# A change to a kernel

A Trainium2 kernel in Tile. Each change is traced through the code before it is run; then its result is given, and at the end why.

## The inputs

From the reference program:

~~~python
D_MODEL = 1024
BATCH = 1
SEQ = 2048
DEPTH = 1
DEC_BATCH = 1
DEC_SEQ = 32
PAST_LEN = 1024
CHUNK = 64
SB_HEADS = 8
SB_HEAD_DIM = 64
SB_WIDTH = SB_HEADS * SB_HEAD_DIM
SB_BLOCK = 128
RW_HEADS = 8
RW_HEAD_DIM = 64
RW_WIDTH = RW_HEADS * RW_HEAD_DIM
DECAY_LORA = 64
AAA_LORA = 64
GATE_LORA = 160
RW_SHIFT_WIDTH = 3 * RW_WIDTH + DECAY_LORA + AAA_LORA + GATE_LORA
PROJ_WIDTH = 3 * SB_WIDTH + RW_SHIFT_WIDTH
FFN_HIDDEN = -(-8 * D_MODEL // (3 * 256)) * 256
RMS_EPS = 1e-6
GN_EPS = 64e-5
DECAY_SCALE = math.exp(-0.5)
kernel_name = 'hybrid_stickbreak_rwkv7_stream_step'
_drawn_inputs = setup_inputs
def setup_inputs(seed: int = 0) -> dict:
    key = jax.random.key(seed)
    ks = jax.random.split(key, 26)
    nrm = lambda i, shape, scale: scale * jax.random.normal(ks[i], shape, jnp.float32)
    L = DEPTH
    return {
        'x_prompt': nrm(0, (BATCH, SEQ, D_MODEL), 1.0),
        'x_sample': nrm(1, (DEC_BATCH, DEC_SEQ, D_MODEL), 1.0),
        'cache_k': nrm(2, (L, DEC_BATCH, PAST_LEN, SB_HEADS, SB_HEAD_DIM), 1.0),
        'cache_v': nrm(3, (L, DEC_BATCH, PAST_LEN, SB_HEADS, SB_HEAD_DIM), 1.0),
        'state_wkv': nrm(4, (L, DEC_BATCH, RW_HEADS, RW_HEAD_DIM, RW_HEAD_DIM), 0.3),
        'state_shift': nrm(5, (L, DEC_BATCH, 1, RW_SHIFT_WIDTH), 1.0),
        'norm_mix_g': 1.0 + nrm(6, (L, D_MODEL), 0.02),
        'w_in': nrm(7, (L, D_MODEL, PROJ_WIDTH), D_MODEL ** -0.5),
        'mu_shift': jax.random.uniform(ks[8], (L, RW_SHIFT_WIDTH), jnp.float32),
        'w0': nrm(9, (L, RW_WIDTH), 0.5),
        'w_decay_up': nrm(10, (L, DECAY_LORA, RW_WIDTH), 0.1 * DECAY_LORA ** -0.5),
        'a0': nrm(11, (L, RW_WIDTH), 0.1),
        'w_aaa_up': nrm(12, (L, AAA_LORA, RW_WIDTH), 0.1 * AAA_LORA ** -0.5),
        'w_gate_up': nrm(13, (L, GATE_LORA, RW_WIDTH), GATE_LORA ** -0.5),
        'k_k': 0.85 + nrm(14, (L, RW_WIDTH), 0.02),
        'k_a': 1.0 + nrm(15, (L, RW_WIDTH), 0.02),
        'r_k': nrm(16, (L, RW_HEADS, RW_HEAD_DIM), 0.1),
        'ln_x_w': 1.0 + nrm(17, (L, RW_WIDTH), 0.02),
        'ln_x_b': nrm(18, (L, RW_WIDTH), 0.02),
        'w_out': nrm(19, (L, D_MODEL, D_MODEL), D_MODEL ** -0.5),
        'norm_ffn_g': 1.0 + nrm(20, (L, D_MODEL), 0.02),
        'w_gate': nrm(21, (L, D_MODEL, FFN_HIDDEN), D_MODEL ** -0.5),
        'w_up': nrm(22, (L, D_MODEL, FFN_HIDDEN), D_MODEL ** -0.5),
        'w_down': nrm(23, (L, FFN_HIDDEN, D_MODEL), FFN_HIDDEN ** -0.5),
        'norm_final_g': 1.0 + nrm(24, (D_MODEL,), 0.02),
    }
def setup_inputs(seed=0):
    import zlib
    import numpy as np
    out = dict(_drawn_inputs(seed))
    spreads = {}
    factors = {'w_decay_up': 5.176,
     'k_k': 64.0,
     'k_a': 2.72,
     'ln_x_w': 8.0,
     'ln_x_b': 8.0,
     'norm_ffn_g': 4.481,
     'norm_final_g': 8.138,
     'cache_k': 3.085}
    for name, (base, spread) in spreads.items():
        noise = np.random.default_rng([zlib.crc32(name.encode()), seed]).standard_normal(out[name].shape)
        drawn = base * np.exp(spread * noise) if base else spread * noise
        out[name] = jnp.asarray(drawn.astype(out[name].dtype))
    for name, factor in factors.items():
        out[name] = (out[name] * factor).astype(out[name].dtype)
    return out
~~~

## The kernel

This version passes the check below. Parts that the changes do not touch are left out, as marked.

~~~python
import math
from contextlib import ExitStack, contextmanager
import concourse.bass as bass
import concourse.tile as tile
from concourse import mybir
from concourse.masks import make_identity
from concourse._compat import with_exitstack
F32 = mybir.dt.float32
F32R = mybir.dt.float32r
AF = mybir.ActivationFunctionType
ALU = mybir.AluOpType
AX = mybir.AxisListType
PSUM = bass.MemoryType.PSUM
DRAM = bass.MemoryType.DRAM
P = 128
D = 1024
KT = D // P
# ... lines 18 to 21 left out
H = 8
# ... lines 23 to 27 left out
CH = 64
NCH = TP // CH
MX = 768
# ... lines 31 to 42 left out
def kernel_body(ctx: ExitStack, tc: tile.TileContext, x_prompt, x_sample, cache_k, cache_v,
                            state_wkv, state_shift, norm_mix_g, w_in, mu_shift, w0, w_decay_up, a0,
                            w_aaa_up, w_gate_up, k_k, k_a, r_k, ln_x_w, ln_x_b, w_out, norm_ffn_g,
                            w_gate, w_up, w_down, norm_final_g,
# ... lines 47 to 49 left out
    PE, ACT, DVE, POOL, SP = nc.tensor, nc.scalar, nc.vector, nc.gpsimd, nc.sync
# ... lines 51 to 68 left out
    mixT_d = dp.tile([D, TT], F32, name="mixT_d")
    x1_d = dp.tile([1408, D], F32, name="x1_d")
    h2_d = dp.tile([TT - 1408, D], F32, name="h2_d")
    bc_d = {(g, i): dp.tile([384, 512], F32, name=f"bc{g}{i}_d") for g in (1, 2) for i in range(7)}
    const = ctx.enter_context(tc.tile_pool(name="const", bufs=1))
    ident = const.tile([P, P], F32, name="ident")
    make_identity(nc, ident)
    neghalf = const.tile([P, H], F32, name="neghalf")
    POOL.memset(neghalf, -0.5)
# ... lines 78 to 80 left out
    POOL.tensor_copy(identr, ident)
# ... lines 82 to 89 left out
    def split(hi, lo, src, eng=None):
        ACT.copy(hi, src)
        (eng or DVE).tensor_tensor(lo, src, f32(hi), ALU.subtract)
    def rms_rstd(pool, ss, n, scale):
        r = pool.tile([P, 1], F32, tag="rstd", name="rstd", bufs=6)
        POOL.tensor_scalar(ss[:n], ss[:n], scale, 1e-6, ALU.mult, ALU.add)
        POOL.tensor_tensor(r[:n], ss[:n], neghalf[:n, 0:1], ALU.pow)
        return r
    with tc.tile_pool(name="pa0", bufs=1) as pe, tc.tile_pool(name="pa1", bufs=1) as pa, \
            tc.tile_pool(name="pa2", bufs=2) as pb, tc.tile_pool(name="pa3", bufs=1, side="right") as pr, \
            tc.tile_pool(name="psA", bufs=5, space=PSUM) as psA, \
            tc.tile_pool(name="psT", bufs=3, space=PSUM) as psT:
        def r4(name):
            return pe.tile([P, D], F32, tag="r4", name=name, bufs=2)
        def x4(name):
            return pr.tile([P, D], F32, tag="x", name=name, bufs=4)
        gb = pe.tile([P, D], F32, name="gb")
        xready = {}
        def prep_x(sb, T0, ti, n):
            xt = x4("xt")
            SP.dma_start(xt[:n], xP[T0 + ti * P:T0 + ti * P + n, :] if n == P else xS)
            ss = pb.tile([P, 1], F32, tag="ss", name="ss", bufs=6)
            junk = pe.tile([P, D], mybir.dt.bfloat16, tag="junk", name="junk", bufs=1)
            ACT.activation(junk[:n], xt[:n], AF.Square, accum_out=ss[:n])
            xready[sb, ti] = (xt, rms_rstd(pb, ss, n, 1.0 / D), n)
        def norm_x(sb, ti):
            xt, rstd, n = xready[sb, ti]
            if rstd is not None:
                DVE.scalar_tensor_tensor(xt[:n], xt[:n], rstd[:n], gb[:n], ALU.mult, ALU.mult)
                xready[sb, ti] = (xt, None, n)
            return xt
        for ti in range(2):
            prep_x(0, 0, ti, P)
            if ti == 1:
                SP.dma_start(gb, norm_mix_g.to_broadcast([P, D]))
        rows = r4("prow")[:, 0:P]
        DVE.memset(rows, 0.0)
        R_MU, R_ST, R_W0, R_A0, R_KK, R_KA, R_RK, R_PV, R_VE = 0, 15, 30, 34, 38, 42, 46, 50, 64
        cols = pe.tile([P, P], F32, name="pcols")
        def load_rows():
# ... lines 130 to 133 left out
            for r0, src in ((R_W0, w0[0]), (R_A0, a0[0]), (R_KK, k_k[0]), (R_KA, k_a[0]),
                            (R_RK, r_k[0].rearrange("h d -> (h d)"))):
                SP.dma_start(rows[r0:r0 + 4, :], src.rearrange("(r p) -> r p", p=P))
        def load_cols():
            pcol = psT.tile([P, 512], F32, tag="tr", name="pcol")
            PE.transpose(pcol[:, 0:P], rows, ident)
            DVE.tensor_copy(cols, pcol[:, 0:P])
        def col(r):
            return cols[:, r:r + 1]
# ... lines 143 to 145 left out
        DVE.memset(shs, 0.0)
        prevc = pa.tile([P, 15], F32, name="prevc")
        DVE.memset(prevc, 0.0)
        mneg = pe.tile([P, MX + 2], F32, tag="df", name="mneg")[:, 0:P]
        POOL.memset(mneg, NEG)
        POOL.affine_select(mneg, mneg, [[1, P]], ALU.is_ge, 0.0, base=0, channel_multiplier=-1)
        POOL.tensor_copy(mnegr, mneg)
        for j in range(4):
            POOL.tensor_copy(mnegs[32 * j:32 * j + 32, :], mneg[0:32, 0:32])
        m64 = pe.tile([P, MX], mybir.dt.bfloat16, name="m64")
        mA = pe.tile([P, P], F32, name="mA")
        POOL.memset(mA, 1.0)
        for r in (0, 64):
            POOL.affine_select(mA[r:r + 64, 0:64], mA[r:r + 64, 0:64], [[1, 64]], ALU.is_gt, 0.0,
                               base=0, channel_multiplier=-1)
            POOL.affine_select(mA[r:r + 64, 64:128], mA[r:r + 64, 64:128], [[1, 64]], ALU.is_ge, 0.0,
# ... lines 162 to 172 stand in the diff
        wdec = pe.tile([P, 512], F32R, name="wdec")
        waaa = pe.tile([P, 512], F32R, name="waaa")
        wlow = pe.tile([P, 512], F32R, name="wlow")
        def low_rank_weights():
            for wt, src, r in ((wdec, w_decay_up[0], 0), (waaa, w_aaa_up[0], 64)):
                raw = r4("rawl")
                SP.dma_start(raw[0:64, 0:512], src)
                SP.dma_start(raw[64:128, 0:512], src)
                ACT.copy(wt, raw[:, 0:512])
                DVE.tensor_tensor(wlow[r:r + 64], raw[r:r + 64, 0:512], f32(wt[r:r + 64]), ALU.subtract)
        order = [("dwda", 0, W3 + 1536, P), ("dg", 0, W3 + 1664, P), ("dg2", 0, W3 + 1792, 32)]
        for c in range(4):
            for nm, base in (("k", W3 + 512), ("r", W3), ("q", 0), ("v", W3 + 1024), ("ka", 512), ("va", 1024)):
                order.append((nm, c, base + c * P, P))
        NG = len(order)
        early = [x for x in order if x[0] in ("dwda", "dg", "dg2", "k", "r", "v")]
# ... lines 189 to 213 left out
        def defer(n, fn):
            later.append([n, fn])
# ... lines 216 to 221 left out
        def superblock(sb, T0, NTILE):
            NP = NTILE * P
            NT = NP + (TS if sb == 0 else 0)
            WT = NP + (CH if sb == 0 else 0)
            NC = WT // CH
# ... lines 227 to 230 left out
            hh = pa.tile([P, KT, MX], F32R, tag="hh", name=f"hh{sb}")
            hl = pa.tile([P, KT, MX], F32R, tag="hl", name=f"hl{sb}")
            todo = list(enumerate(tiles))
            ahead = [2, 3] if sb == 0 else []
            def need(cols_):
                while todo and todo[0][1][0] < cols_:
                    ti, (t0, n) = todo.pop(0)
                    if (sb, ti) not in xready:
                        prep_x(sb, T0, ti, n)
                    xt = norm_x(sb, ti)
                    xready.pop((sb, ti))
                    if ti + 4 < len(tiles):
                        ahead.append(ti + 4)
                    for q in range(2):
                        pt = psT.tile([P, 4, P], F32, tag="tr", name="pt")
                        for k in range(4):
                            kt = 4 * q + k
                            PE.transpose(pt[:, k, 0:n], xt[:n, kt * P:(kt + 1) * P], ident[:n, :n])
# ... lines 249 to 252 left out
                while ahead:
                    ti = ahead.pop(0)
                    if (sb, ti) not in xready and ti in [t[0] for t in todo]:
                        prep_x(sb, T0, ti, tiles[ti][1])
            def tok_major(dst, src, copy):
                for q0 in range(0, len(tiles), 4):
                    pt = psT.tile([P, 4, P], F32, tag="tr", name="ptok")
                    m = min(q0 + 4, NTILE) - q0
                    for ti in range(q0, min(q0 + 4, len(tiles))):
                        t0, n = tiles[ti]
                        PE.transpose(pt[0:n, ti - q0, :], src[:, t0:t0 + n], ident)
# ... lines 264 to 267 left out
            def colgroup(w, wd, evac):
                wh, wl = w
                for si, (s0, s1) in enumerate(slices):
                    need(s1)
                    if sb == 0 and si == 1 and not later:
                        load_cols()
                    ps = psA.tile([P, 512], F32, tag="mm", name="mm")
                    i = 0
                    for a_, b_ in ((wh, hh), (wl, hh), (wh, hl)):
                        for kt in range(KT):
                            PE.matmul(ps[0:wd, 0:s1 - s0], a_[:, kt, 0:wd], b_[:, kt, s0:s1],
                                      start=i == 0, stop=i == 3 * KT - 1)
                            i += 1
                    evac(ps, s0, s1)
            def shift_group(w, ri, wd, dst):
                xp = pe.tile([P, MX + 2], F32, tag="xp", name="xp", bufs=2)
                ACT.copy(xp[0:wd, 0:1], prevc[0:wd, ri:ri + 1])
                def evac(ps, s0, s1):
                    e = min(s1, NP)
                    ACT.copy(xp[0:wd, 1 + s0:1 + e], ps[0:wd, 0:e - s0])
                    if s1 > NP:
                        ACT.copy(xp[0:wd, NP + 2:NP + 2 + TS], ps[0:wd, NP - s0:s1 - s0])
# ... lines 290 to 293 left out
                df = pe.tile([P, MX + 2], F32, tag="df", name="df")
# ... lines 295 to 297 left out
                DVE.scalar_tensor_tensor(dst[0:wd, 0:NP], df[0:wd, 0:NP], mu, xp[0:wd, 1:NP + 1],
                                         ALU.mult, ALU.add)
                if sb == 0:
                    ACT.copy(shs[0:wd, ri:ri + 1], xp[0:wd, NP + 1 + TS:NP + 2 + TS])
                    DVE.scalar_tensor_tensor(dst[0:wd, NP:NT], df[0:wd, NP + 1:NP + 1 + TS], mu,
                                             xp[0:wd, NP + 2:NP + 2 + TS], ALU.mult, ALU.add)
            def c3(t):
                return t[:, 0:WT].rearrange("p (c t) -> p c t", t=CH)
            def chunk_dst(dram_fn, j0, n, src):
                np_ = min(j0 + n, NCP) - j0
                if np_ > 0:
                    SP.dma_start(dram_fn(ch0 + j0, np_), src(0, np_))
                if j0 + n > NCP:
                    SP.dma_start(dram_fn(NCH, 1), src(n - 1, 1))
            thst = pe.tile([P, MX], F32R, tag="thst", name="thst")
            dast = pe.tile([P, MX], F32R, tag="dast", name="dast")
            sgt = pe.tile([P, 2, MX], F32R, tag="KB", name="sgt")
            sgh, sgl = sgt[:, 0], sgt[:, 1]
            sg2 = pe.tile([P, 2, MX], F32R, tag="QR", name="sg2")[0:96, 0]
            bon = pa.tile([P, 6, H], F32, tag="bon", name="bon", bufs=2)
            live = {}
            def g_dwda(w, c):
                dwda = pe.tile([P, MX], F32, tag="t_a", name="dwda")
                shift_group(w, 12, P, dwda)
                th = pe.tile([P, MX], F32, tag="t_b", name="th")
# ... lines 323 to 328 left out
            def g_dg(w, c):
                dg = pe.tile([P, MX], F32, tag="av", name="dg")
# ... lines 331 to 333 left out
            def g_dg2(w, c):
                dg2 = pe.tile([P, MX], F32, tag="kk", name="dg2")
# ... lines 336 to 339 left out
                wgt = pr.tile([P, 2, MX], F32R, tag="hl6", name="wgt", bufs=1).rearrange("p a b -> p (a b)")
                wg = [wgt[:, i * 512:(i + 1) * 512] for i in range(3)]
                raw = r4("rawg")
# ... lines 343 to 348 left out
                def gate():
                    for ti, (t0, n) in enumerate(tiles):
                        ps = psA.tile([P, 512], F32, tag="mm", name="gps")
                        for i, (a_, b_) in enumerate(((sgh, wg[0]), (sgl, wg[0]), (sgh, wg[1]),
                                                      (sg2, wg[2][0:96]))):
                            PE.matmul(ps[0:n], a_[:, t0:t0 + n], b_, start=i == 0, stop=i == 3)
                        gg = x4("gg0")
                        ACT.copy(gg[0:n, 0:512], ps[0:n])
                        tk = T0 + t0 if n == P else TP
                        SP.dma_start(g_d[tk:tk + n], gg[0:n, 0:512])
                defer(2, gate)
            def g_k(w, c):
                cs0 = c * P
                kr = pe.tile([P, MX], F32, tag="kr", name="kr")
                live["kr"] = kr
                shift_group(w, 4 + c, P, kr)
                def stage1():
                    sg = pe.tile([P, MX], F32, tag="t_a", name="sg")
                    av = pe.tile([P, MX], F32, tag="av", name="av")
                    for (s0, s1) in slices:
                        both = [(psA.tile([P, 512], F32, tag="mm", name="lora"), *x) for x in
                                ((wdec, thst, sg, R_W0, 0), (waaa, dast, av, R_A0, 64))]
                        for ps, wt, st, dst, r0, r in both:
                            PE.matmul(ps[:, 0:s1 - s0], wt[:, cs0:cs0 + P], st[:, s0:s1], start=True, stop=False)
                        for ps, wt, st, dst, r0, r in both:
                            PE.matmul(ps[:, 0:s1 - s0], wlow[r:r + 64, cs0:cs0 + P], st[r:r + 64, s0:s1],
                                      start=False, stop=True)
                        for ps, wt, st, dst, r0, r in both:
                            ACT.activation(dst[:, s0:s1], ps[:, 0:s1 - s0], AF.Sigmoid, bias=col(r0 + c))
                    if sb == 0:
                        for t in (kr, sg, av):
                            POOL.memset(t[:, NT:WT], 0.0)
                    cs = pe.tile([P, MX], F32, tag="t_b", name="cs")
                    DVE.tensor_tensor_scan(cs[:, 0:WT], m64[:, 0:WT], sg[:, 0:WT], 0.0, ALU.mult, ALU.add)
                    tmp = pe.tile([P, MX], F32, tag="t_a", name="tmp")
                    ACT.activation(tmp[:, 0:WT], kr[:, 0:WT], AF.Square, scale=col(R_KK + c))
                    defer(1, lambda: stage2(av, cs, tmp))
                def stage2(av, cs, tmp):
                    E65 = pe.tile([P, 12, 65], F32, tag="E65", name="E65")
                    Em = pe.tile([P, MX], F32, tag="Em", name="Em")
                    POOL.memset(E65[:, :, 0:1], 1.0)
                    ACT.activation(E65[:, 0:NC, 1:65], c3(cs), AF.Exp, scale=-DS)
                    ACT.activation(Em[:, 0:WT], cs[:, 0:WT], AF.Exp, scale=DS)
                    for e in range(2):
# ... lines 393 to 412 stand in the diff
                    POOL.tensor_tensor(QR[:, 0:NC, 64:128], c3(rr), E65[:, 0:NC, 1:65], ALU.mult)
                    POOL.tensor_tensor(kk[:, 0:WT], kk[:, 0:WT], av[:, 0:WT], ALU.mult)
                    POOL.tensor_tensor(KB[:, 0:NC, 64:128], c3(kk), c3(Em), ALU.mult)
                    DVE.tensor_scalar(av[:, 0:WT], av[:, 0:WT], -1.0, col(R_KA + c), ALU.add, ALU.mult)
                    DVE.scalar_tensor_tensor(kr[:, 0:WT], av[:, 0:WT], 1.0, kr[:, 0:WT], ALU.add, ALU.mult)
                    POOL.tensor_tensor(KB[:, 0:NC, 0:64], c3(kr), c3(Em), ALU.mult)
                    DVE.scalar_tensor_tensor(rr[:, 0:WT], rr[:, 0:WT], col(R_RK + c), kr[:, 0:WT],
                                             ALU.mult, ALU.mult)
                    chunk_dst(lambda a, m: QR_d[a:a + m, c].rearrange("j p t -> p j t"), 0, NC,
                              lambda o, m: QR[:, o:o + m, :])
                    defer(3, lambda: scores(rr, KB, QR))
                def scores(rr, KB, QR):
                    psb = psT.tile([P, 512], F32, tag="tr", name="psb")
                    for ti, (t0, n) in enumerate(tiles):
                        PE.matmul(psb[0:n, 2 * ti:2 * ti + 2], rr[:, t0:t0 + n], bones2, start=True, stop=True)
                    ACT.copy(bon[:, 0:NTILE, 2 * c:2 * c + 2],
                                    psb[:, 0:2 * NTILE].rearrange("p (t h) -> p t h", h=2))
                    if sb == 0:
                        ACT.copy(bon[0:TS, NTILE, 2 * c:2 * c + 2], psb[0:TS, 2 * NTILE:2 * NTILE + 2])
                    for j0 in range(0, NC, 4):
                        nj = min(4, NC - j0)
                        pt = psT.tile([P, 4, P], F32, tag="tr", name="ptk")
                        for j in range(nj):
                            PE.transpose(pt[:, j, :], KB[:, j0 + j, :], ident)
# ... lines 437 to 440 left out
                        a4 = r4("a4").rearrange("p (j e t) -> p j e t", j=4, e=2)
                        pss = [psA.tile([P, 4, P], F32, tag="mm", name=f"a4ps{e}") for e in range(2)]
                        for j in range(nj):
                            for e, ps in enumerate(pss):
                                PE.matmul(ps[:, j, :], KB[64 * e:64 * e + 64, j0 + j, :],
                                          QR[64 * e:64 * e + 64, j0 + j, :], start=True, stop=True)
                        for e, ps in enumerate(pss):
                            DVE.tensor_tensor(a4[:, 0:nj, e, :], ps[:, 0:nj, :],
                                              mA.unsqueeze(1).to_broadcast([P, nj, P]), ALU.mult)
# ... lines 450 to 453 left out
                defer(1, stage1)
            def g_r(w, c):
                rr = pe.tile([P, MX], F32, tag="rr", name="rr")
                live["rr"] = rr
                shift_group(w, c, P, rr)
                if sb == 0:
                    POOL.memset(rr[:, NT:WT], 0.0)
            def inverse(c):
# ... lines 462 to 473 left out
                def part(i0, i1):
                    for i in range(i0, i1):
# ... lines 476 to 478 left out
                        DVE.tensor_tensor(tv, At[0:n, i, i + 1:32].unsqueeze(2).to_broadcast([n, m, i + 1]),
                                          Ti[0:n, i, 0:i + 1].unsqueeze(1).to_broadcast([n, m, i + 1]), ALU.mult)
# ... lines 481 to 491 left out
                for k, (i0, i1) in enumerate((i, min(i + w_, 31)) for i in range(0, 31, w_)):
                    defer(k + 1, lambda i0=i0, i1=i1: part(i0, i1))
            def g_v(w, c):
                cs0 = c * P
                vx = pr.tile([P, MX], F32, tag="qf", name="vx", bufs=2)
# ... lines 497 to 505 left out
                defer(1, fin)
                if c == 3:
                    defer(4 if sb == 2 else 5, outputs)
                    if sb == 2:
                        defer(2, last_rows)
            def outputs():
                ln = x4("ln")
                SP.dma_start(ln[:, 0:512], ln_x_w.to_broadcast([P, 512]))
                SP.dma_start(ln[:, 512:1024], ln_x_b.to_broadcast([P, 512]))
                lnw, lnb = ln[:, 0:512], ln[:, 512:1024]
                def load(ti, t0, n):
# ... lines 517 to 520 left out
                    defer(1, lambda: work(t, ti, tk, n))
                def work(t, ti, tk, n):
                    gg, vv = t[0:n, 0:512], t[0:n, 512:1024]
                    v3 = vv.rearrange("p (h d) -> p h d", d=HD)
                    DVE.tensor_tensor(v3, v3, bon[0:n, ti, :].unsqueeze(2).to_broadcast([n, H, HD]), ALU.mult)
                    DVE.tensor_tensor(vv, vv, lnb[0:n], ALU.add)
                    POOL.tensor_tensor(vv, vv, gg, ALU.mult)
                    DVE.tensor_tensor(gg, gg, lnw[0:n], ALU.mult)
                    defer(1, lambda: store(t, tk, n))
# ... lines 530 to 532 left out
                for ti, (t0, n) in enumerate(tiles):
                    defer(ti + 1, lambda ti=ti, t0=t0, n=n: load(ti, t0, n))
            def g_qk(w, c, dst, keep):
                qf = pr.tile([P, MX], F32, tag="qf", name="qf", bufs=2)
                qhl = pr.tile([P, 2, MX], F32R, tag="hl6", name="qhl", bufs=1)
                qh, ql = qhl[:, 0], qhl[:, 1]
                def evac(ps, s0, s1):
                    ACT.copy(qf[:, s0:s1], ps[:, 0:s1 - s0])
                    ACT.copy(qh[:, s0:s1], ps[:, 0:s1 - s0])
                    DVE.tensor_tensor(ql[:, s0:s1], ps[:, 0:s1 - s0], f32(qh[:, s0:s1]), ALU.subtract)
# ... lines 543 to 551 left out
            def g_ka(w, c):
# ... lines 553 to 560 left out
                defer(1, fin)
            def g_va(w, c):
                vq = pr.tile([P, MX], F32, tag="qf", name="vq", bufs=2)
                def evac(ps, s0, s1):
                    ACT.copy(vq[:, s0:s1], ps[:, 0:s1 - s0])
                colgroup(w, P, evac)
                dv = pr.tile([P, 2, MX], F32, tag="hl6", name="dv", bufs=1)[:, 0]
# ... lines 568 to 576 left out
                def fin():
# ... lines 578 to 585 left out
                    for q0 in range(0, NTILE, 4):
                        pt = psT.tile([P, 4, P], F32, tag="tr", name="pdv")
                        m = min(q0 + 4, NTILE) - q0
                        for i in range(m):
                            PE.transpose(pt[:, i, :], dv[:, (q0 + i) * P:(q0 + i + 1) * P], ident)
                        vs = r4("vs").bitcast(F32R).rearrange("p (j h e) -> p j h e", j=4, h=2)
# ... lines 592 to 595 left out
                defer(1, fin)
            handlers = dict(dwda=g_dwda, dg=g_dg, dg2=g_dg2, k=g_k, r=g_r, q=g_q, v=g_v, ka=g_ka, va=g_va)
            for g in range(NG):
# ... lines 599 to 605 left out
                nm, c, _, _ = orders[sb][g]
                n0 = list(later)
                handlers[nm](loaded.pop(i), c)
                run_deferred(n0)
                load_raw(i + 4)
        def last_rows():
            for sh, dst in ((shp, prompt_shift), (shs, sample_shift)):
                pt = psT.tile([P, 512], F32, tag="tr", name="ptsh")
                PE.transpose(pt[0:15, 0:P], sh, ident)
# ... lines 615 to 654 left out
    def wo_rows(psum, w, ops, xt, n, dst):
        mh, ml = ops
        ps = psum.tile([P, 512], F32, tag="mo", name="mo")
        for j, (a_, b_) in enumerate(((mh, w[0]), (mh, w[1]), (ml, w[0]))):
            for kt in range(KT):
                PE.matmul(ps[0:n], a_[:, kt, 0:n], b_[:, kt, :], start=j + kt == 0, stop=j == 2 and kt == KT - 1)
            yield 1.7
        DVE.tensor_tensor(dst, ps[0:n], xt[:n], ALU.add)
    with tc.tile_pool(reuse_waits="tile", name="bp", bufs=6) as bp, \
            tc.tile_pool(reuse_waits="tile", name="bk", bufs=6) as bk, \
            tc.tile_pool(reuse_waits="tile", name="bq", bufs=3) as bq, \
            tc.tile_pool(reuse_waits="tile", name="br", bufs=2) as br, \
            tc.tile_pool(reuse_waits="tile", name="psZ", bufs=3, space=PSUM) as psZ, \
            tc.tile_pool(reuse_waits="tile", name="psW", bufs=2, space=PSUM) as psW, \
            tc.tile_pool(reuse_waits="tile", name="psO", bufs=1, space=PSUM) as psO, \
            tc.tile_pool(reuse_waits="tile", name="psR", bufs=1, space=PSUM) as psR, \
            tc.tile_pool(reuse_waits="tile", name="psX", bufs=1, space=PSUM) as psX:
        NB, LAG, LAG2, LOOK, RW = 12, 4, 2, 8, PAST + TS + 1
        def stick(z, R, n, before):
            ACT.activation(R[:, 0:n], z[:, 0:n], AF.Sigmoid, scale=-0.125)
            rv = R[:, 0:n][:, ::-1]
            DVE.tensor_tensor_scan(rv, rv, z[:, 0:n], before, ALU.mult, ALU.bypass)
        def s_stick(z, R, b, k0, n):
# ... lines 678 to 680 left out
            DVE.tensor_tensor_scan(rv, rv, rv, R[:, k0 + n:k0 + n + 1], ALU.mult, ALU.bypass)
            POOL.tensor_tensor(b[:, 0:n], b[:, 0:n], R[:, k0 + 1:k0 + n + 1], ALU.mult)
# ... lines 683 to 705 left out
        def scores(h, qg, kc, j):
# ... lines 707 to 710 left out
            PE.matmul(z[:, 0:n], state[h, qg][:, 0, js], k[:, 0:n], start=True, stop=False)
            PE.matmul(z[:, 0:n], state[h, qg][:, 1, js], k[:, 0:n], start=False, stop=kc != qg)
            if kc == qg:
                PE.matmul(z[:, n - P:n], identr, mnegr, start=False, stop=True)
# ... lines 715 to 717 left out
        def turn(h, qg, kc, kb):
            j0 = kb if kc == qg else 0
            pt = psW.tile([P, 512], F32, tag="wt", name="wt")
            for j in range(j0, 4):
                PE.transpose(pt[:, j * P:(j + 1) * P], state[h, qg, kc, j][:, kb * P:(kb + 1) * P], ident)
# ... lines 723 to 727 left out
        def values(h, qg, kc, kb):
# ... lines 729 to 731 left out
            if kc == qg and kb == 0:
                state[h, qg, "o"] = psO.tile([P, 512], F32, tag="av", name="av")
            av = state[h, qg, "o"]
            PE.matmul(av[:, c0:], v[:, kb, :], wh[:, c0:], start=kc == qg and kb == 0, stop=False)
            PE.matmul(av[:, c0:], v[:, kb, :], wl[:, c0:], start=False, stop=kc == 0 and kb == 3)
            if kc == 0 and kb == 3:
                ob = bq.tile([64, 512], F32, tag="ob", name="ob", bufs=1)
                oT = bq.tile([64, 512], F32, tag="oT", name="oT", bufs=2)
                for j in range(4):
                    ACT.activation(ob[:, j * P:(j + 1) * P], av[64:128, j * P:(j + 1) * P], AF.Identity,
                                   bias=state[h, "ve"][:, 4 * qg + j:4 * qg + j + 1])
                DVE.tensor_tensor(oT, av[0:64, :], ob, ALU.add)
# ... lines 744 to 771 left out
        def s_turn(kc, e):
            n = TS if kc == 2 else 512
            pt = psW.tile([P, 512], F32, tag="wt", name="wts")
            for k0 in range(0, n, P):
                m = min(P, n)
                PE.transpose(pt[0:m, k0:k0 + P], state["b", kc, e][:, k0:k0 + m], ident)
# ... lines 778 to 781 left out
        def s_values(kc, e):
            n = TS if kc == 2 else 512
            if kc == 2 and e == 0:
                av = psO.tile([P, 512], F32, tag="av", name="avs")
                state["o"] = av
                PE.matmul(av[0:64, 0:H * TS], vTs[:, 0:HD], zr.to_broadcast([TS, H * TS]), start=True, stop=False)
            av, wT = state["o"], state["w", kc, e]
            for k0 in range(0, n, P):
                m = min(P, n)
                for c in range(4):
                    h = 2 * c + e
                    vv = vTs[:, h * HD:(h + 1) * HD] if kc == 2 else state["ck", kc][:, k0 // P, h * HD:(h + 1) * HD]
                    PE.matmul(av[0:64, h * TS:(h + 1) * TS], vv, wT[0:m, k0 + 32 * c:k0 + 32 * c + 32],
                              start=False, stop=kc == 0 and k0 == 384 and e == 1 and c == 3)
            if kc == 0 and e == 1:
                os_ = bq.tile([64, 512], F32, tag="oT", name="os", bufs=2)
                ACT.copy(os_[:, 0:256], av[0:64, 0:256])
                SP.dma_start(mixT_d[0:512, TP:TT].rearrange("(h d) q -> d h q", d=HD),
                             os_[:, 0:256].rearrange("d (h q) -> d h q", q=TS))
        done = dict(values=0, rows=0)
# ... lines 802 to 844 left out
        def normalise(Yt, t0, n):
# ... lines 846 to 850 left out
            st = br.tile([P, 2, H], F32, tag="lnst", name="lnst")
            DVE.tensor_reduce(st[0:n, 0], y3, AX.X, ALU.add)
            DVE.scalar_tensor_tensor(y3, st[0:n, 0].unsqueeze(2).to_broadcast([n, H, HD]), -1.0 / HD, y3,
                                     ALU.mult, ALU.add)
# ... lines 855 to 857 left out
            DVE.tensor_reduce(st[0:n, 1], sq[0:n].rearrange("p (h d) -> p h d", d=HD), AX.X, ALU.add)
            POOL.tensor_scalar(st[0:n, 1], st[0:n, 1], 1.0 / HD, 64e-5, ALU.mult, ALU.add)
            POOL.tensor_tensor(st[0:n, 1], st[0:n, 1], neghalf[0:n], ALU.pow)
            yield
            DVE.tensor_tensor(y3, y3, st[0:n, 1].unsqueeze(2).to_broadcast([n, H, HD]), ALU.mult)
            eng = DVE if t0 == TP - P else POOL
            eng.tensor_tensor(Yt[0:n], Yt[0:n], gl[0:n], ALU.mult)
            eng.tensor_tensor(Yt[0:n], Yt[0:n], ge[0:n], ALU.add)
# ... lines 866 to 868 left out
            for c in range(4):
                PE.transpose(pt[:, c, 0:n], Yt[0:n, c * P:(c + 1) * P], ident[0:n, 0:n])
# ... lines 871 to 875 left out
        def recurrence():
            up_ = slice(64, 128)
            def final_state(S, dst):
                pt = psR.tile([P, 512], F32, tag="rw", name="sft")
                for h in range(H):
                    PE.transpose(pt[0:64, h * 64:(h + 1) * 64], S[up_, h * 64:(h + 1) * 64], ident[up_, up_])
# ... lines 882 to 911 left out
            def merge1(c):
# ... lines 913 to 917 left out
                for h in range(H):
                    PE.matmul(mp[96:128, h * 32:(h + 1) * 32], AB[64:96, h, 32:64], T1[64:96, h, :],
# ... lines 920 to 922 left out
            def merge2(c):
# ... lines 924 to 927 left out
                for h in range(H):
                    PE.matmul(xp_[64:96, h * 32:(h + 1) * 32], M[96:128, h, :], TTt[96:128, h, 32:64],
# ... lines 930 to 938 left out
            sv_ = br.tile([64, H, 64], F32, tag="Us", name="s0")
            SP.dma_start(sv_, state_wkv[0, 0].rearrange("h v n -> v h n"))
            pt = psR.tile([P, 512], F32, tag="rw", name="s0t")
            for h in range(H):
                PE.transpose(pt[0:64, h * 64:(h + 1) * 64], sv_[:, h, :], ident[0:64, 0:64])
# ... lines 944 to 951 left out
            for ci, ch in enumerate(seq):
# ... lines 953 to 956 left out
                for h, hs in heads:
                    PE.matmul(up[up_, hs], QA[:, h, 0:64], VST[:, hs], start=True, stop=True)
# ... lines 959 to 966 left out
                for h, hs in heads:
                    PE.matmul(sp_[up_, hs], TTt[up_, h, :], Us[up_, hs], start=True, stop=True)
# ... lines 969 to 975 left out
                for h, hs in heads:
                    PE.matmul(np_[up_, hs], KBt[:, hs], VS[:, hs], start=True, stop=True)
# ... lines 978 to 981 left out
                DVE.tensor_tensor(Sn[up_], np_[up_], VST[up_], ALU.add)
                s3 = Sn[up_].rearrange("p (h v) -> p h v", h=H)
                DVE.tensor_tensor(s3, s3, PC[up_, ch, :].unsqueeze(2).to_broadcast([64, H, 64]), ALU.mult)
# ... lines 985 to 988 left out
                for h, hs in heads:
                    PE.matmul(yp[e:e + 64, hs], QA[:, h, 64:128], VST[:, hs], start=h == 0, stop=False)
                for h, hs in heads:
                    PE.matmul(yp[e:e + 64, hs], AB[up_, h, 64:128], VS[up_, hs], start=False, stop=h == H - 1)
# ... lines 993 to 1042 left out
    with tc.tile_pool(reuse_waits="tile", name="c1", bufs=1) as cp, tc.tile_pool(reuse_waits="tile", name="psM", bufs=6, space=PSUM) as psM, \
            tc.tile_pool(reuse_waits="tile", name="psC", bufs=2, space=PSUM) as psT:
        bops = {nm: tuple(cp.tile([P, 4, HM], F32R, tag=f"{nm}{l}", name=f"{nm}{l}") for l in "hl") for nm in OPS}
        def row2(name):
            return cp.tile([P, D], F32, tag="row", name=name, bufs=3)
        def row_stats(src, n, junk):
            ss = cp.tile([P, 1], F32, tag="ss", name="ss", bufs=4)
            ACT.activation(junk[:n], src, AF.Square, accum_out=ss[:n])
            return rms_rstd(cp, ss, n, 1.0 / D)
        def to_columns(nm, o, m, src):
            pt = psT.tile([P, 4, P], F32, tag="tr", name="pt")
            for k in range(4):
                PE.transpose(pt[:, k, 0:m], src[:, k * P:(k + 1) * P], ident[:m, :m])
            h_, l_ = bops[nm]
            split(h_[:, :, o:o + m], l_[:, :, o:o + m], pt[:, :, 0:m])
        def first_columns(c):
# ... lines 1059 to 1064 left out
            src = dict(b11=ra[:m, lo], t1=rb[:m, lo], t2=rc[:m, lo], t3=rc[:m, hi], b21=ra[:m, hi], b22=rb[:m, hi],
                       t4=ra[:m, hi])
            DVE.tensor_tensor(src["t3"], rb[:m, hi], rb[:m, lo], ALU.subtract)
            DVE.tensor_tensor(src["t1"], rb[:m, lo], ra[:m, lo], ALU.subtract)
            DVE.tensor_tensor(src["t2"], rb[:m, hi], rb[:m, lo], ALU.subtract)
            for nm in OPS:
                if nm == "t4":
                    DVE.tensor_tensor(src[nm], ra[:m, hi], rc[:m, lo], ALU.subtract)
                to_columns(nm, o, m, src[nm])
# ... lines 1074 to 1077 left out
        with tc.tile_pool(reuse_waits="tile", name="co", bufs=2) as co:
            gb = co.tile([P, D], F32, name="gb", bufs=1)
            SP.dma_start(gb, norm_ffn_g.to_broadcast([P, D]))
# ... lines 1081 to 1088 left out
            for at, (t0, n, i, dhs) in enumerate(tiles):
                ops = wo_load(wpool, t0, n)
                if i is not None:
                    x1s[0, i] = cp.tile([P, D], F32, tag="x1", name="x1", bufs=6)
# ... lines 1093 to 1095 left out
                    for _ in wo_rows(psM, w[dh], ops, xt, n, xt[:n] if i is None else x1s[0, i][:n, cs]):
                        pass
                    if i is None:
                        SP.dma_start(x1_d[t0:t0 + n, cs], xt)
                for _ in range(2):
                    next(ws, None)
                if i is not None:
                    xt = row2("h2")
                    rstd = row_stats(x1s[0, i][:n], n, xt)
                    DVE.scalar_tensor_tensor(xt[:n], x1s[0, i][:n], rstd[:n], gb[:n], ALU.mult, ALU.mult)
                    SP.dma_start(h2_d[t0 - groups[0][0]:t0 - groups[0][0] + n], xt[:n])
                if at in ready:
                    first_columns(ready[at])
        wstack.close()
        with tc.tile_pool(reuse_waits="tile", name="cw", bufs=5, side="right") as cw, \
                tc.tile_pool(reuse_waits="tile", name="cf", bufs=2) as cf:
            gains, raws, hid = {}, {}, {}
# ... lines 1113 to 1120 stand in the diff
                    else:
                        SP.dma_start(raw, src[0, :, j * P:(j + 1) * P].rearrange("(k p) c -> p k c", p=P))
            def prepare(g, c):
                t0, n = groups[g]
                half, o = n // 2, c * P
                m = min(P, half - o)
                ra, rb, rc = row2("ha"), row2("hb"), row2("hc")
                for r, t in ((ra, t0 + o), (rb, t0 + half + o)):
                    SP.dma_start(r[:m], x1_d[t:t + m])
                    rstd = row_stats(r[:m], m, rc)
                    DVE.scalar_tensor_tensor(r[:m], r[:m], rstd[:m], gains["g"][:m], ALU.mult, ALU.mult)
                lo, hi = slice(0, 512), slice(512, 1024)
                t4 = cw.tile([P, 4, P], F32, tag="s", name="t4", bufs=3).rearrange("p a b -> p (a b)")
                DVE.tensor_tensor(rc[:m, hi], rb[:m, hi], rb[:m, lo], ALU.subtract)
                DVE.tensor_tensor(rb[:m, lo], rb[:m, lo], ra[:m, lo], ALU.subtract)
                DVE.tensor_tensor(rc[:m, lo], rb[:m, hi], rb[:m, lo], ALU.subtract)
                DVE.tensor_tensor(t4[:m], ra[:m, hi], rc[:m, lo], ALU.subtract)
# ... lines 1138 to 1148 left out
            def weights(j):
                u, g = raws.pop(("u", j)), raws.pop(("g", j))
                a11, a12, a21, a22 = u[:, 0:4], u[:, 4:8], g[:, 0:4], g[:, 4:8]
                def s(nm, x, y, op):
                    t = cw.tile([P, 4, P], F32, tag="s", name=nm, bufs=3)
# ... lines 1154 to 1160 left out
                s1 = s("s1", a21, a22, ALU.add)
                yield halves(a11, DVE)
                s2 = s("s2", s1, a11, ALU.subtract)
                yield halves(s2, DVE)
                yield halves(s1, POOL)
                yield halves(s("s3", a11, a21, ALU.subtract), POOL)
                yield halves(a12, POOL)
                yield halves(s("s4", a12, s2, ALU.subtract), POOL)
                yield halves(a22, POOL)
            def hidden(g, j):
                n = groups[g][1] // 2
                left = weights(j)
                q1, u2, u3, u4 = (cf.tile([P, HM], F32, tag=nm, name=nm, bufs=1)[:, 0:n] for nm in ("q1", "u2", "u3", "u4"))
                def product(nm):
                    ps = psM.tile([P, 512], F32, tag="mo", name="p" + nm)[:, 0:n]
                    (wh, wl), (bh, bl) = next(left), bops[nm]
                    i = 0
                    for a_, b_ in ((wh, bh), (wl, bh), (wh, bl)):
                        for k in range(4):
                            PE.matmul(ps, a_[:, k, :], b_[:, k, 0:n], start=i == 0, stop=i == 11)
                            i += 1
                    return ps
                def halve(cs, gate, up):
                    ACT.activation(gate, gate, AF.Silu)
                    DVE.tensor_tensor(up, up, gate, ALU.mult)
# ... lines 1186 to 1188 left out
                DVE.tensor_tensor(u2, product("t2"), q1, ALU.add)
                yield
                p5 = product("t1")
                DVE.tensor_tensor(u4, p5, u2, ALU.add)
                yield
                DVE.tensor_tensor(u3, product("t3"), u2, ALU.add)
                DVE.tensor_tensor(u2, p5, u3, ALU.add)
                yield
                c11 = product("b21")
                DVE.tensor_tensor(c11, c11, q1, ALU.add)
                dh = cf.tile([P, D], F32R, tag="dh", name="dh")
                dl = cf.tile([P, D], F32R, tag="dl", name="dl")
# ... lines 1201 to 1206 left out
                DVE.tensor_tensor(c12, c12, u4, ALU.add)
                halve(slice(n, 2 * n), u2, c12)
                yield
                DVE.tensor_tensor(u3, product("t4"), u3, ALU.add)
                halve(slice(0, n), u3, c11)
            def down(g, js):
                last = js[-1] == NJ - 1
                for i, (t0, n) in enumerate(row_tiles(g)):
                    x1 = x1s[g, i]
                    for dh in range(2):
                        ds_ = slice(dh * 512, dh * 512 + 512)
                        ps = psM.tile([P, 512], F32, tag="mo", name="dn")
                        k = 0
                        for j in js:
                            hh, hl, wh, wl = hid[g, j]
                            for a_, b_ in ((hh, wh), (hl, wh), (hh, wl)):
                                PE.matmul(ps[0:n], a_[:, i * P:i * P + n], b_[:, ds_],
                                          start=k == 0, stop=k == 3 * len(js) - 1)
                                k += 1
                        DVE.tensor_tensor(x1[:n, ds_], x1[:n, ds_], ps[0:n], ALU.add)
                    if last:
                        yt = row2("yt")
                        rstd = row_stats(x1[:n], n, yt)
                        DVE.scalar_tensor_tensor(yt[:n], x1[:n], rstd[:n], gains["g"][:n], ALU.mult, ALU.mult)
                        SP.dma_start(yP[t0:t0 + n, :] if n == P else yS, yt[:n])
                        if g + 1 < len(groups) and i < len(row_tiles(g + 1)):
                            fetch_x1(g + 1, i)
            def fetch_x1(g, i):
                x1 = x1s[g, i] = cp.tile([P, D], F32, tag="x1", name="x1", bufs=6)
# ... lines 1236 to 1243 stand in the diff
                    steps = hidden(g, j)
# ... lines 1245 to 1250 stand in the diff
                        if more and j == NJ - 1:
# ... lines 1252 to 1257 stand in the diff
                        prepare(g + 1, j // 4 - 1)
                    if more and j == 15:
                        gain(norm_final_g.unsqueeze(0).to_broadcast([P, D]))
                if more:
                    for i in range(3, 7):
                        next_columns(g + 1, i)
                down(g, (NJ - 2, NJ - 1))
_INS = ("x_prompt", "x_sample", "cache_k", "cache_v", "state_wkv", "state_shift", "norm_mix_g", "w_in", "mu_shift",
        "w0", "w_decay_up", "a0", "w_aaa_up", "w_gate_up", "k_k", "k_a", "r_k", "ln_x_w", "ln_x_b", "w_out",
        "norm_ffn_g", "w_gate", "w_up", "w_down", "norm_final_g")
_OUTS = ((1, TP, D), (1, TS, D), (1, 1, TP, H, HD), (1, 1, TP, H, HD), (1, 1, H, HD, HD), (1, 1, 1, RWW),
         (1, 1, TS, H, HD), (1, 1, TS, H, HD), (1, 1, H, HD, HD), (1, 1, 1, RWW))
def kernel(**inputs):
    import numpy as _np
    import concourse.bacc as _bacc
    from concourse.bass_utils import run_bass_kernel_spmd as _run
# ... lines 1274 to 1285 left out
~~~

## The check

Each version is built for the chip and then run in the instruction-level simulator with its race detector on. The run must end, and the outputs must be finite and agree with the reference within bounds. A version can fail by a data race, a semaphore race, a deadlock, NaN or inf, wrong values, a read of memory that it has not written, or a refusal by the build. The simulator fills memory that was never written with NaN and refuses most reads of bytes that still belong to an earlier tile. Tile gives a tile its slot at its first write; tiles of one tag take their slots in the order in which the code first writes them, while other ready work may be reordered; a deadlock over slots is found when the kernel is built. The race detector takes semaphore waits and drains, with what follows from them, as order. Queue order serves between TensorE's matmuls and transposes, except in the row-tile case below; on another engine it does not order a compute instruction's write after an earlier compute instruction's read, whatever the distance. It also counts as data races, when nothing orders them, two engines on one PSUM bank and 32-partition quadrant, reads included; two matmuls from different row tiles of one tiling mode into one bank and quadrant; and two Pool instructions in which different Q7 cores both read or both write the same 16 partitions, the cores being counted from each operand's start partition. A wait on an engine's compute instruction covers its earlier compute instructions. Most reads of SBUF or PSUM bytes last written under another tensor's name are refused, padding included.

## Change 1, to the kernel above

~~~diff
--- before.py
+++ after.py
@@ -162,11 +162,18 @@
                                base=0, channel_multiplier=-1)
         DVE.memset(m64, 1.0)
         DVE.memset(m64.rearrange("p (c t) -> p c t", t=CH)[:, :, 0:1], 0.0)
-        bones = pe.tile([P, P], F32, name="bones")
-        DVE.memset(bones, 0.0)
-        DVE.memset(bones[0:64, 0:64], 1.0)
-        DVE.memset(bones[64:128, 64:128], 1.0)
-        bones2 = pe.tile([P, 2], F32, name="bones2")
+        selh = pe.tile([12, P], F32, name="selh")
+        POOL.memset(selh, 1.0)
+        bones2 = pe.tile([P, 8], F32, name="bones2")
+        bones2, selt = bones2[:, 0:2], bones2[0:12, 2:8]
+        sel = r4("sel")[0:12]
+        blk, odd = sel[:, 0:12].rearrange("r (t e) -> r t e", e=2), sel[:, 16:18]
+        POOL.memset(blk, 1.0)
+        POOL.affine_select(blk, blk, [[-2, 6], [-1, 2]], ALU.is_equal, 0.0, base=0, channel_multiplier=1)
+        DVE.tensor_reduce(selt, blk, AX.X, ALU.add)
+        DVE.tensor_reduce(odd, blk.rearrange("r t e -> r e t"), AX.X, ALU.add)
+        s2 = selh.rearrange("r (e c) -> r e c", e=2)
+        DVE.tensor_tensor(s2, s2, odd.unsqueeze(2).to_broadcast([12, 2, 64]), ALU.mult)
         DVE.memset(bones2, 0.0)
         DVE.memset(bones2[0:64, 0:1], 1.0)
         DVE.memset(bones2[64:128, 1:2], 1.0)
@@ -393,20 +400,33 @@
                         POOL.tensor_copy(PC[64:128, ch0:ch0 + NCP, 2 * c + e], E65[64 * e:64 * e + 64, 0:NCP, 64])
                         if sb == 0:
                             POOL.tensor_copy(PC[64:128, NCH:NCH + 1, 2 * c + e], E65[64 * e:64 * e + 64, NCP:NC, 64])
-                    nrm = pe.tile([P, MX], F32, tag="t_b", name="nrm")
+                    nt = (WT + P - 1) // P
+                    ps = psT.tile([P, 512], F32, tag="tr", name="nps")
+                    st = pe.tile([P, MX], F32, tag="t_b", name="st")[:, 0:12]
+                    if WT < 6 * P:
+                        POOL.memset(st, 1.0)
+                    for ti in range(nt):
+                        n = min(P, WT - ti * P)
+                        PE.matmul(ps[0:n, 2 * ti:2 * ti + 2], tmp[:, ti * P:ti * P + n], bones2, start=True, stop=True)
+                    DVE.tensor_scalar_max(st[:, 0:2 * (WT // P)], ps[:, 0:2 * (WT // P)], 1e-24)
+                    if WT % P:
+                        DVE.tensor_scalar_max(st[0:WT % P, 2 * nt - 2:2 * nt], ps[0:WT % P, 2 * nt - 2:2 * nt], 1e-24)
+                    POOL.tensor_tensor(st, st, neghalf[:, 0:1].to_broadcast([P, 12]), ALU.pow)
+                    defer(1, lambda: stage3(av, E65, Em, st))
+                def stage3(av, E65, Em, st):
+                    rr = live["rr"]
+                    kk = pe.tile([P, MX], F32, tag="kk", name="kk")
+                    pn = psT.tile([P, 512], F32, tag="tr", name="pn")
+                    PE.transpose(pn[0:12, 0:P], st, ident)
+                    rn = pe.tile([P, MX], F32, tag="t_b", name="rn")[0:12]
+                    DVE.tensor_tensor(rn.rearrange("r (t n) -> r t n", n=P), pn[0:12, 0:P].unsqueeze(1).to_broadcast([12, 6, P]),
+                                      selt.unsqueeze(2).to_broadcast([12, 6, P]), ALU.mult)
                     for s0 in range(0, WT, 512):
                         s1 = min(s0 + 512, WT)
-                        ps = psA.tile([P, 512], F32, tag="mm", name="nps")
-                        PE.matmul(ps[:, 0:s1 - s0], bones, tmp[:, s0:s1], start=True, stop=True)
-                        ACT.activation(nrm[:, s0:s1], ps[:, 0:s1 - s0], AF.Sqrt)
-                    POOL.tensor_scalar_max(nrm[:, 0:WT], nrm[:, 0:WT], 1e-12)
-                    DVE.reciprocal(nrm[:, 0:WT], nrm[:, 0:WT])
-                    defer(1, lambda: stage3(av, E65, Em, nrm))
-                def stage3(av, E65, Em, nrm):
-                    rr = live["rr"]
-                    kk = pe.tile([P, MX], F32, tag="kk", name="kk")
-                    DVE.scalar_tensor_tensor(kk[:, 0:WT], kr[:, 0:WT], col(R_KK + c), nrm[:, 0:WT],
-                                             ALU.mult, ALU.mult)
+                        ps = psA.tile([P, 512], F32, tag="mm", name="nbc")
+                        PE.matmul(ps[:, 0:s1 - s0], selh, rn[:, s0:s1], start=True, stop=True)
+                        DVE.scalar_tensor_tensor(kk[:, s0:s1], kr[:, s0:s1], col(R_KK + c), ps[:, 0:s1 - s0],
+                                                 ALU.mult, ALU.mult)
                     KB = pe.tile([P, 12, P], F32, tag="KB", name="KB")
                     QR = pe.tile([P, 12, P], F32, tag="QR", name="QR")
                     POOL.tensor_tensor(QR[:, 0:NC, 0:64], c3(kk), E65[:, 0:NC, 0:64], ALU.mult)
@@ -1113,8 +1133,9 @@
             def gain(src):
                 g = gains["g"] = cf.tile([P, D], F32, tag="g", name="g", bufs=1)
                 SP.dma_start(g, src)
-            def load_raws(j):
-                for nm, src in (("u", w_up), ("g", w_gate), ("d", w_down)):
+            def load_raws(j, names="gud"):
+                for nm in names:
+                    src = dict(u=w_up, g=w_gate, d=w_down)[nm]
                     raws[nm, j] = raw = cw.tile([P, KT, P], F32, tag="raw", name="raw" + nm, bufs=RAW)
                     if nm == "d":
                         SP.dma_start(raw.rearrange("p k c -> p (k c)"), src[0, j * P:(j + 1) * P, :])
@@ -1236,8 +1257,7 @@
                 t = groups[g][0] + i * P
                 SP.dma_start(x1, x1_d[t:t + P])
             NJ = FF // P
-            load_raws(0)
-            gain(norm_ffn_g.to_broadcast([P, D]))
+            load_raws(0, "gu")
             for g in range(len(groups)):
                 more = g + 1 < len(groups)
                 for j in range(NJ):
@@ -1245,6 +1265,8 @@
                     with priority(tc, -200 if g + j == 0 else 0):
                         for _ in range(3):
                             next(steps)
+                    if g + j == 0:
+                        load_raws(0, "d")
                     if j and j % 2 == 0:
                         down(g, (j - 2, j - 1))
                     for i, _ in enumerate(steps):
@@ -1252,6 +1274,8 @@
                             next_columns(g + 1, i)
                     if j < NJ - 1 or more:
                         load_raws((j + 1) % NJ)
+                    if g + j == 0:
+                        gain(norm_ffn_g.to_broadcast([P, D]))
                     if more and j == 1 and g:
                         gain(norm_ffn_g.to_broadcast([P, D]))
                     if more and j in (4, 8, 12):
~~~

### Trace

1. The hunks, in order.
- H1: `bones` goes. New are `selh` [12,128], `bones2` widened to [P,8] and split into views `bones2` (columns 0:2) and `selt` (rows 0:12, columns 2:8), and `sel` (tag `r4`, bufs 2) with views `blk` and `odd`.
- H2: `stage2` forms per-token norms in psT tile `nps` (tag `tr`) and `st` (tag `t_b`). `stage3` adds psT tile `pn`, `rn` (tag `t_b`) and psA tiles `nbc` (tag `mm`).
- H3: `load_raws` takes `names`; the default order becomes g, u, d (tag `raw`, bufs RAW).
- H4: the first call loads g and u only; the first `gain` (tag `g`, bufs 1) leaves.
- H5: `load_raws(0, "d")` follows the third `next(steps)` at g=j=0.
- H6: the first `gain` follows `load_raws(1)`.

2. H1, values. `blk[r,t,e]` keeps 1 where r − 2t − e = 0. Row 0 gives (0,0), row 5 gives (2,1), row 11 gives (5,1). The reduce over e gives `selt[r,t]` = 1 for t = r//2. The reduce over t gives `odd[r,e]` = 1 for e = r%2. Then `selh[r, 64e+c]` = 1 for e = r%2. The pattern `[[-2, 6], [-1, 2]]` has two pairs for the two free dims of `blk`.

3. H1, writers. `POOL.memset(blk, 1.0)` covers columns 0:12 of `sel`; `odd` (16:18) is written by its reduce before the product reads it. Does `DVE.memset(bones2, 0.0)` wipe `selt`? The name was rebound to `bones2[:, 0:2]`, so columns 2:8 keep their values. Rows 12:128 of those columns are never read. All operands of the added instructions start at partition 0 with 12 partitions, so only Q7 core 0 works on the Pool instructions, and the DVE product has both SBUF inputs in quadrant 0.

4. H1, tag `r4` slots. `prow` holds slot 0 until `load_cols` transposes it for the last time, at sb 0, si 1. `sel` takes slot 1 and is released after the two reduces, which depend only on the Pool setup. `rawl` tiles previously alternated with `prow` held; now they additionally wait for `sel`, whose readers wait on nothing later. No cycle forms.

5. H2, `stage2` loop. `bon` has 6 tile columns and MX = 768, so WT ≤ 768. The calls that set NTILE are left out. Two shapes fit the code: sb 0 with NTILE 5, WT = 704, and NTILE 6 or 5 elsewhere, WT = 768 or 640.
- WT = 704: nt = 6; ti 0 has n = 128, columns 0:2; ti 4 columns 8:10; ti 5 has n = 64, `ps[0:64, 10:12]`. DVE reads `ps[:, 0:10]` and `ps[0:64, 10:12]`, exactly the written region. `st[64:128, 10:12]` comes from the memset, 1.0.
- WT = 768: no memset; `ps[:, 0:12]` is fully written.
- WT = 640: nt = 5; columns 10:12 come from the memset.
So every byte of `st` that `pow` reads has a writer under its own name. `tmp[:, 0:WT]` is written in full by the Square, after `kr[:, NT:WT]` was zeroed.

6. Do six `start=True` matmuls in one bank spoil each other? The Trainium skill, page "PSUM — Partial Sum Buffer", states that the first-matmul flag clears the written-bits of the bank, not the data, and warns of two open groups in one bank. Each matmul here has `start=True, stop=True` and nothing accumulates later, so the earlier columns stay. All six contract over 128 partitions, one row tile. Only DVE reads `nps`, after TensorE, and Tile serialises same-bank pairs of two engines.

7. Tag `t_b` slots. The sequence per c is `cs`, `st`, `rn`, next `cs`; the pool has bufs 1. `st` is first written (memset or max) after the readers of `cs`, the two Exp activations, written earlier in `stage2`. `rn` is written by the DVE product, which reads `pn` and `selt`, not `st`. The last reader of `st` is `PE.transpose(pn[0:12, 0:P], st, ident)`, which precedes it and needs only a `tr` slot. The readers of `rn` are the `nbc` matmuls in the same `stage3`. `nrm` lived from `stage2` to `stage3` before, and the pair `st`, `rn` spans the same stages, so the next `t_b` tile is still written after them in program order. The psT tiles `nps` and `pn` are each consumed inside their own function, so three `tr` slots hold no waiting cycle.

8. H2, the arithmetic. `st[p, 2ti+h]` = max(Σ tmp over head h, 1e-24)^(−0.5) = 1/max(norm, 1e-12), the old value. `pn[r,p]` = `st[p,r]`. `rn[r, 128t+p]` = `pn[r,p]`·[t = r//2], written over all 768 columns. The matmul gives out[m,s] = Σ_r `selh[r,m]`·`rn[r,s]`, leaving r = 2t + m//64, which is token s, head m//64. The other eleven terms are zero times a finite number. Padding tokens 672:704 give 1e12, finite, times `kr` = 0. Slices are 0:512 and 512:WT, each within one bank. fp32 operands are used throughout; a sum with one non-zero term adds little error.

9. H2, legality. The DVE product has one PSUM tensor input (`pn`) and one SBUF input; the `scalar_tensor_tensor` likewise has `ps` alone in PSUM, with the pointer scalar in SBUF. The same skill page allows VectorE one PSUM tensor input. Pool touches only SBUF (`st`, `neghalf`), all 128 partitions from 0, each core on its own 16. The broadcast of `neghalf[:, 0:1]` is a free-dim step of 0 on a read. The transpose input is [128,12] with row stride 768, output 12 partitions from 0. The `nbc` matmul has K = 12 from partition 0, one matmul per bank tile, so no two row tiles meet in a bank. SBUF: `selh` replaces `bones` at 512 bytes per partition; the data of `bones2` grows by 24 bytes.

10. H3 to H5, tag `raw`. `weights` pops u and g by name at its first `next`. Where is `("d", j)` popped? In lines 1201 to 1206, left out, after the `dh`, `dl` tiles. Visible yields before that point: after `t2`, after `u4`, after `u2`: three, with a possible fourth in lines 1186 to 1188. Three `next(steps)` stop at or before the third visible yield, so `load_raws(0, "d")` runs before that block. For slots: the value of RAW is left out. Each trip still loads three tiles and they are all read within their own trip j; swapping g and u changes which earlier tile frees the slot, always one from an earlier trip or, for d, possibly one whose readers are traced later only if RAW < 3, which the old order would equally have needed to exceed, since u and g are both read until the last `halves`.

11. H4, H6, `gains["g"]`. Printed readers are `prepare` (j in 4, 8, 12) and `down` with `last`. At g = 0 the gain is set at the end of j = 0, before `prepare` at j = 4; j = 15 loads the final gain; `down` with `last` runs after the loop. `hidden` shows no use of `gains`. The sequence on the single slot is unchanged.

12. Weighing. No fault follows from the printed lines. The riskiest new access is the write of `rn` into the single `t_b` slot that `st` holds; it is closed by the transpose into `pn`, which is the last reader of `st` and the source of `rn`. Remaining doubt lies in the unseen pop of `("d", 0)` and in builder rules for the 12-row operands. The forecast is a pass.

Verdict before the run: it passes the check (chance of passing: 80 in 100).

### Result

The version passed the check.

## Why change 1 passed

A near version read memory that it had not written, or went out of bounds:

~~~text
RuntimeError: Attempt to read data for sbuf tensor st_6893 (id: 805) accessed memory that's potentially conflicting with
  - cs_6793 (line 388, id: 790)
~~~

From that version to this one:

~~~diff
--- before.py
+++ after.py
@@ -404,5 +404,5 @@
                     ps = psT.tile([P, 512], F32, tag="tr", name="nps")
                     st = pe.tile([P, MX], F32, tag="t_b", name="st")[:, 0:12]
-                    if WT % P:
+                    if WT < 6 * P:
                         POOL.memset(st, 1.0)
                     for ti in range(nt):
~~~

The change replaces a norm tile written over all `WT` columns with a 12-column tile `st` that `POOL.tensor_tensor(st, st, neghalf[:, 0:1].to_broadcast([P, 12]), ALU.pow)` always reads whole. The two `tensor_scalar_max` lines write only columns `0:2 * (WT // P)` and, for a ragged tail, rows `0:WT % P` of two more. `st` takes the single `t_b` slot after `cs`, so any unwritten byte still belongs to `cs`. The rule comes from the check: most reads of bytes last written under another tensor's name are refused.

The guard `if WT < 6 * P:` before `POOL.memset(st, 1.0)` closes this. It fires for every width short of 768, and at 768 the first max fills all 12 columns. The near version used `if WT % P:`, which skips the memset when `WT` is a multiple of 128 below 768. At 640, for example, columns 10:12 get no writer; the calls that set NTILE are left out, so that width is likely, not shown. The message names a read of `st_6893` conflicting with `cs_6793`, which fits; the reader is likely the `pow`, which the message does not name.

On a chip those stale values would reach `rn` through the product with `selt`; their effect there is not run.

The trace in hindsight. Step 5 decided it: it ran WT = 704, 768 and 640 and found a writer for every byte of `st`, the memset supplying columns 10:12 at 640. Two side remarks were false, without effect on the verdict. Step 4 said that `sel` is released after the two reduces, but `odd` is a view of `sel`, so its last reader is the later product into `s2`; that product waits on nothing later either. Step 10 said that u and g are both read until the last `halves`, but that one takes `a22`, a view of g, and u is last read for `s4` just before it.

Step 5 guessed NTILE from left-out calls; the near version's failure supports a multiple of 128 below 768 without fixing its value. Step 10 rested on the left-out pop of `("d", j)`, a possible unseen yield and the unprinted RAW. The pass settles these for the build and simulator, and also the builder's acceptance of the 12-row operands doubted in step 12. Step 12 ranked the `rn` slot reuse riskiest; the near version shows the partial fill of `st` was the live risk.

To carry over. When a fixed-width tile in a shared tag slot is filled by writes sized from a variable width but read whole, test the guard on its memset at every width: full, ragged, and an exact multiple of 128 below full.
